# A change to a kernel

A Trainium2 kernel in raw Bass. Each change is traced through the code before it is run; then its result is given, and at the end why.

## The inputs

From the reference program:

~~~python
D_MODEL = 1024
BATCH = 1
SEQ = 1024
DEPTH = 2
DEC_BATCH = 1
DEC_SEQ = 32
PAST_LEN = 2048
CHUNK = 64
A_HEADS = 4
A_HEAD_DIM = 64
A_WIDTH = A_HEADS * A_HEAD_DIM
A_CHUNK = 128
B_HEADS = 8
B_KV_HEADS = 2
HEAD_DIM = 64
B_WIDTH = B_HEADS * HEAD_DIM
B_KV_WIDTH = B_KV_HEADS * HEAD_DIM
IDX_HEADS = 4
IDX_DIM = 64
TOPK_MAX = 256
Q_BLOCK = 128
ROPE_THETA = 10000.0
C_GROUPS = 4
C_WIDTH = 256
CONV_WIDTH = 31
MIX_WIDTH = A_WIDTH + B_WIDTH + C_WIDTH
D_FF = -(-(8 * D_MODEL) // (3 * 256)) * 256
N_MOD = 6
EPS = 1e-6
IN_SIZES = (2 * A_WIDTH, B_WIDTH, B_KV_WIDTH, B_KV_WIDTH, IDX_HEADS * IDX_DIM, IDX_DIM, IDX_HEADS, 2 * C_WIDTH)
N_IN = 2 * A_WIDTH + B_WIDTH + 2 * B_KV_WIDTH + IDX_HEADS * IDX_DIM + IDX_DIM + IDX_HEADS + 2 * C_WIDTH
kernel_name = 'hybrid_streaming_encoder_step'
_drawn_inputs = setup_inputs
def setup_inputs(seed: int = 0) -> dict:
    key = jax.random.key(seed)
    kk = jax.random.split(key, 26)
    nrm = lambda k, shape, s: jax.random.normal(k, shape, jnp.float32) * s
    return {
        'x_prompt': nrm(kk[0], (BATCH, SEQ, D_MODEL), 1.0),
        'x_sample': nrm(kk[1], (DEC_BATCH, DEC_SEQ, D_MODEL), 1.0),
        'cache_k': nrm(kk[2], (DEPTH, DEC_BATCH, PAST_LEN, B_KV_HEADS, HEAD_DIM), 1.0),
        'cache_v': nrm(kk[3], (DEPTH, DEC_BATCH, PAST_LEN, B_KV_HEADS, HEAD_DIM), 1.0),
        'cache_kidx': nrm(kk[4], (DEPTH, DEC_BATCH, PAST_LEN, IDX_DIM), 1.0),
        'state_conv': nrm(kk[5], (DEPTH, DEC_BATCH, CONV_WIDTH - 1, C_WIDTH), 0.5),
        'c_prompt': nrm(kk[6], (BATCH, D_MODEL), 1.0),
        'c_sample': nrm(kk[7], (DEC_BATCH, D_MODEL), 1.0),
        'w_ada': nrm(kk[8], (DEPTH, D_MODEL, N_MOD * D_MODEL), 0.5 * D_MODEL ** -0.5),
        'b_ada': nrm(kk[9], (DEPTH, N_MOD * D_MODEL), 0.01),
        'g_norm1': 1.0 + nrm(kk[10], (DEPTH, D_MODEL), 0.01),
        'g_norm2': 1.0 + nrm(kk[11], (DEPTH, D_MODEL), 0.01),
        'w_in': nrm(kk[12], (DEPTH, D_MODEL, N_IN), D_MODEL ** -0.5),
        'w_spatial': nrm(kk[13], (DEPTH, A_HEADS, A_CHUNK, A_CHUNK), A_CHUNK ** -0.5),
        'b_spatial': 1.0 + nrm(kk[14], (DEPTH, A_HEADS, A_CHUNK), 0.1),
        'w_dw': nrm(kk[15], (DEPTH, CONV_WIDTH, C_WIDTH), CONV_WIDTH ** -0.5),
        'b_dw': nrm(kk[16], (DEPTH, C_WIDTH), 0.01),
        'g_cnorm': 1.0 + nrm(kk[17], (DEPTH, C_WIDTH), 0.01),
        'w_out': nrm(kk[18], (DEPTH, MIX_WIDTH, D_MODEL), MIX_WIDTH ** -0.5),
        'w_gate': nrm(kk[19], (DEPTH, D_MODEL, D_FF), D_MODEL ** -0.5),
        'w_up': nrm(kk[20], (DEPTH, D_MODEL, D_FF), D_MODEL ** -0.5),
        'w_down': nrm(kk[21], (DEPTH, D_FF, D_MODEL), D_FF ** -0.5),
        'g_final': 1.0 + nrm(kk[22], (D_MODEL,), 0.01),
    }
def setup_inputs(seed=0):
    import zlib
    import numpy as np
    out = dict(_drawn_inputs(seed))
    spreads = {}
    factors = {'b_ada': 3.325,
     'g_norm1': 4.915,
     'g_norm2': 8.0,
     'b_spatial': 3.802,
     'b_dw': 8.0,
     'g_cnorm': 8.0,
     'g_final': 5.646}
    for name, (base, spread) in spreads.items():
        noise = np.random.default_rng([zlib.crc32(name.encode()), seed]).standard_normal(out[name].shape)
        drawn = base * np.exp(spread * noise) if base else spread * noise
        out[name] = __import__('jax').numpy.asarray(drawn.astype(out[name].dtype))
    for name, factor in factors.items():
        out[name] = (out[name] * factor).astype(out[name].dtype)
    return out
~~~

## The kernel

This version passes the check below. Parts that the changes do not touch are left out, as marked.

~~~python
from contextlib import ExitStack
import numpy as np
import concourse.bass as bass
from concourse import mybir
ALU = mybir.AluOpType
ACT = mybir.ActivationFunctionType
AX = mybir.AxisListType
F32 = mybir.dt.float32
F32R = mybir.dt.float32r
BF16 = mybir.dt.bfloat16
U32 = mybir.dt.uint32
P = 128
D = 1024
KD = D // P
SEQ, DEC, PAST = 1024, 32, 2048
TOK = SEQ + DEC
NT, TW = 3, TOK // 3
DEPTH = 2
HD = 64
QB = SEQ // P
FF = 22
GROUPS = (6, 5, 6, 5)
# ... lines 23 to 25 left out
CB = 32
HPB = 1 + SEQ // CB + 2
HPW = HPB * CB
# ... lines 29 to 32 left out
SEARCHED = list(range(2, QB))
WIDTHS = [(i + 1) * P for i in SEARCHED] + [SAMPLE_KEYS]
SC_AT = [sum(WIDTHS[:n]) for n in range(len(WIDTHS) + 1)]
NSRCH = len(WIDTHS)
BITS = 31
PAIRS_IN = {4: (0, 7), 5: (7, 14), 6: (14, 20)}
# ... lines 39 to 42 left out
ST_GATE, ST_SAMPLED, ST_CONV = 0, 2, 3
# ... lines 44 to 60 left out
OUT_STRIPS = 8
ROTATED = [S_KIW, S_QI0, S_QI1, S_K, S_Q0, S_Q1, S_Q2, S_Q3]
COPIED = [S_CA0, S_CG0, S_CA1, S_CG1, S_AV0, S_AV1, S_AU0, S_AU1, S_V]
FIRST_OUT = IN_STRIPS
FIRST_FF = FIRST_OUT + OUT_STRIPS
STRIPS = FIRST_FF + 2 * FF + len(GROUPS) * KD
# ... lines 67 to 73 left out
V_G1, V_G2, V_BADA, V_BDW, V_GCN, V_BS = 0, 8, 16, 64, 128, 130
V_COLS = 386
# ... lines 76 to 82 stand in the diff
        self.sem, self.per_layer, self.first = sem, per_layer, first
    def at(self, l, n):
        assert not isinstance(n, int) or isinstance(l, int) or n + self.first > 0
        return l * self.per_layer + (n + self.first)
def build(nc, a, o):
    a, o = dict(a), dict(o)
    with ExitStack() as ctx:
        def signal(name, per_layer, first=0):
            return Signal(ctx.enter_context(nc.semaphore(name)), per_layer, first)
        base = nc.sbuf_base + (-nc.sbuf_base) % 64
        end = nc.sbuf_usable_end
        def place(name, off, shape, dt):
            size = int(np.prod(shape[1:])) * (2 if dt == BF16 else 4)
            assert base + off + size <= end, (name, base + off + size - end)
            return nc.alloc_sbuf_tensor_at(name, shape, dt, offset=base + off)
        X_O = 0
        H_O = X_O + KD * TILE
        RING_O = H_O + 2 * KD * TILE
        R_O = RING_O + 5 * 4096
# ... lines 102 to 119 left out
        w_ada0 = [place(f"w_ada0_{s}", o, [P, 4, D], F32) for s, o in enumerate((H_O, H_O + 16384, R_O, R_O + 16384))]
# ... lines 121 to 127 left out
        assert CW_O + CONV_SLOTS * 4096 <= R_O + 6 * TILE
        ada_row = [place(f"ada_row{s}", R_O + 8 * TILE + s * 2048, [2, 4 * P], F32) for s in range(2)]
        qi = place("qi", R_O + 6 * TILE, [P, 2, TOK], F32)
        ki = place("ki", R_O + 8 * TILE, [P, TOK], F32)
        notsel = place("notsel", R_O + 6 * TILE, [P, SC_AT[-1]], BF16)
        SC_O = R_O + 9 * TILE
        score = place("score", SC_O, [P, SC_AT[-1]], F32)
        kcache = place("kcache", SC_O, [P, PAST], F32)
        vcache = place("vcache", SC_O + PAST * 4, [P, PAST // P, 2, P], F32)
        Z_O = SC_O + SC_AT[-1] * 4
        swapped = place("swapped", Z_O, [P, TOK], F32)
        wiT = place("wiT", Z_O + ZB, [P, TOK], F32)
        co = place("co", Z_O + ZB, [P, SEQ // CB + 1, CB], F32)
        st_tmp = place("st_tmp", Z_O + ZB, [P, TOK], F32)
        rank = place("rank", Z_O, [P, SEQ], F32)
        rank_samp = place("rank_samp", SC_O, [P, SAMPLE_KEYS], F32)
        CS_O = Z_O + 2 * ZB
# ... lines 145 to 151 stand in the diff
        sumsq = place("sumsq", H_O + (KD + 7) * TILE, [P, TOK], F32)
        rstd = place("rstd", R_O + 3 * TILE, [P, TOK], F32)
        xn = [place(f"xn{s}", R_O + (4 + s) * TILE, [P, TOK], F32) for s in range(2)]
        hf = [place(f"hf{s}", R_O + (6 + s) * TILE, [P, TOK], F32) for s in range(2)]
        m_hi = place("m_hi", R_O, [P, KD, TOK], F32R)
        m_lo = place("m_lo", R_O + KD * TILE, [P, KD, TOK], F32R)
        a_hi = place("a_hi", R_O, [P, GROUPS[0], TOK], F32R)
        a_lo = place("a_lo", R_O + GROUPS[0] * TILE, [P, GROUPS[0], TOK], F32R)
        silu = place("silu", R_O + 2 * GROUPS[0] * TILE, [P, TOK], F32)
        act_f = place("act_f", R_O + (2 * GROUPS[0] + 1) * TILE, [P, TOK], F32)
        at = [CS_O + 2 * TILE]
        def small(name, shape, dt):
            t = place(name, at[0], shape, dt)
# ... lines 165 to 171 stand in the diff
        qi_samp = small("qi_samp", [P, 2 * DEC], F32)
        ones_r = small("ones_r", [P, P], F32R)
        neg_ident = small("neg_ident", [P, 4, P], BF16)
        neg_fold = small("neg_fold", [DEC, 4, DEC], BF16)
        notsel_diag = small("notsel_diag", [P, P], BF16)
        fold = small("fold", [P, DEC], F32)
        wsel = small("wsel", [P, DEC], F32)
        wcol = small("wcol", [P, 1], F32)
        wi = small("wi", [P, QB + 1, 4], F32)
        cond_in = small("cond_in", [P, KD, 2], F32)
        cond = small("cond", [P, KD, 2], F32)
        mod_raw = small("mod_raw", [P, 2, 48], F32)
# ... lines 184 to 189 stand in the diff
        relu = probs
        s_sgn = small("s_sgn", [P, NSRCH], F32)
        s_rank = small("s_rank", [P, NSRCH], F32)
        s_need = small("s_need", [P, NSRCH], F32)
        s_thr = small("s_thr", [P, NSRCH], U32)
        s_cand = small("s_cand", [P, NSRCH], U32)
        s_cnt = small("s_cnt", [P, NSRCH], F32)
# ... lines 197 to 203 stand in the diff
        mean_w = con[:, C_MEAN:C_MEAN + P]
        def tiles3(bank):
# ... lines 206 to 208 left out
        def stat_parts(s):
            if s == ST_SAMPLED:
                return [(src[:, :, SEQ:TOK], st_tmp[:, at:at + 2 * DEC].rearrange("p (a b) -> p a b", a=2),
                         ps[:, 6, at:at + 2 * DEC].rearrange("p (a b) -> p a b", a=2)) for src, at in ((gv, 0), (cy, 2 * DEC))]
            src = gv[:, s - ST_GATE, 0:SEQ] if s < ST_SAMPLED else cy[:, s - ST_CONV, 0:SEQ]
            return [(src.rearrange("p (a b) -> p a b", a=2), st_tmp[:, 0:SEQ].rearrange("p (a b) -> p a b", a=2), ps[:, 6:8, :])]
        DMA = 16
        const_loaded = signal("const_loaded", 0)
        x_loaded = signal("x_loaded", 0)
        consts_made = signal("consts_made", 0)
        cond_ready = signal("cond_ready", 0)
        vec_loaded = signal("vec_loaded", DMA)
        rot_loaded = signal("rot_loaded", DMA)
        wsp_loaded = signal("wsp_loaded", DMA)
# ... lines 223 to 236 stand in the diff
        rms_summed = signal("rms_summed", 2)
        rstd_ready = signal("rstd_ready", 2)
# ... lines 239 to 241 left out
        w_loaded = signal("w_loaded", STRIPS * DMA)
        w_hi_ready = signal("w_hi_ready", STRIPS)
        w_ready = signal("w_ready", STRIPS, 1)
        w_used = signal("w_used", STRIPS, 2)
# ... lines 246 to 253 left out
        ki_twice = signal("ki_twice", DMA)
        ki_stored = signal("ki_stored", DMA)
# ... lines 256 to 307 left out
        silu_ready = signal("silu_ready", FF, 1)
        act_ready = signal("act_ready", FF, 1)
        a_hi_ready = signal("a_hi_ready", FF)
        a_ready = signal("a_ready", FF)
        x_fed = signal("x_fed", len(GROUPS) * KD, 1)
# ... lines 313 to 315 left out
        G_STRIP = [FIRST_FF + 2 * sum(GROUPS[:g]) + g * KD for g in range(len(GROUPS))]
# ... lines 317 to 319 left out
        DOTS = [(n, i, c, min(512, (i + 1) * P - c), hp) for n, i in enumerate(SEARCHED)
# ... lines 321 to 323 left out
        def settle(eng):
            eng.sem_inc(carried.sem, 1)
# ... lines 326 to 328 left out
        def _(sp):
            sp.dma_start(con[:], a["consts"]).then_inc(const_loaded.sem, 16)
# ... lines 331 to 342 stand in the diff
                    settle(sp)
                    sp.dma_start(w_raw[:, 0:nk, :], src).then_inc(w_loaded.sem, 16)
                def load_ada(m, slot):
                    sp.wait_ge(ada_used.sem, ada_used.at(l, m - 1))
                    settle(sp)
                    sp.dma_start(w_ada[slot][:], a["w_ada"][l, m]).then_inc(ada_loaded[slot].sem, 16)
                load_strip(0, a["w_in"][l, 0])
                sp.wait_ge(x_fed.sem, x_fed.at(l, 0))
                sp.wait_ge(ada_used.sem, ada_used.at(l, 0))
                settle(sp)
                sp.dma_start(vec[:], a["vec"][l]).then_inc(vec_loaded.sem, 16)
# ... lines 354 to 360 left out
                for j in range(IN_STRIPS):
# ... lines 362 to 383 left out
                    if j == 9:
# ... lines 385 to 387 left out
                        sp.dma_start(o["cs"][l], hp[:, :, HPW - CW + 1:HPW]).then_inc(conv_stored.sem, 16)
# ... lines 389 to 405 left out
                def bring_back(d):
                    sp.dma_start(x[:, d, :], a["x"][:, d, :] if l == 0 else a["xs"][:, d, :]).then_inc(x_back[d // 4].sem, 16)
# ... lines 408 to 413 stand in the diff
                settle(sp)
                sp.dma_start(kcache[:], a["kcache"][l]).then_inc(kv_cached.sem, 16)
# ... lines 416 to 419 left out
                for j in range(1, OUT_STRIPS):
                    load_strip(FIRST_OUT + j, a["w_out"][l, j])
                    if j == 1:
                        sp.wait_ge(c_ready.sem, c_ready.at(l, 2))
                        settle(sp)
                        for d in range(4, KD):
# ... lines 426 to 433 stand in the diff
                            load_strip(G_STRIP[g] + e, a["w_up"][l, G_BLOCK[g], e])
                    with sp.Fori(1, nf) as f:
# ... lines 436 to 446 left out
            for i in range(KD):
                sp.wait_ge(h_hi_ready.sem, h_hi_ready.at(DEPTH, i + 1))
# ... lines 449 to 451 left out
            for done in (ki_stored, kv_stored, av_stored, conv_stored):
                sp.wait_ge(done.sem, done.at(DEPTH, 0))
        @block.gpsimd
        def _(pool):
            for l in range(DEPTH):
                def split_lo(j, slot):
                    pool.wait_ge(w_hi_ready.sem, w_hi_ready.at(l, j + 1))
                    nc.gpsimd.tensor_tensor(w_lo[slot][:], w_raw[:], w_hi[slot][:].bitcast(F32), ALU.subtract)\
                        .then_inc(w_ready.sem, 1)
                def rotate(n):
                    j = ROTATED[n]
                    rows = 64 if j == S_KIW else P
                    dst = ki[0:64, :] if j == S_KIW else qi[:, j - S_QI0, :] if j <= S_QI1 else k[:] if j == S_K else q[:, j - S_Q0, :]
                    pool.wait_ge(z_rot.sem, z_rot.at(l, n + 1))
                    nc.gpsimd.tensor_tensor(swapped[0:rows, :], swapped[0:rows, :], cossin[0:rows, 1, :], ALU.mult).then_inc(z_sin.sem, 1)
                    pool.wait_ge(z_sin.sem, z_sin.at(l, n + 1))
                    nc.gpsimd.tensor_tensor(dst, dst, swapped[0:rows, :], ALU.add).then_inc((idx_rot if n < 3 else kv_rot).sem, 1)
# ... lines 469 to 475 left out
                for j in range(2, IN_STRIPS):
# ... lines 477 to 479 left out
                    if j == S_QI1 + 2:
                        pool.wait_ge(wsp_loaded.sem, wsp_loaded.at(l, 16))
                        settle(pool)
                        nc.gpsimd.affine_select(out=wsp[:], in_=wsp[:], compare_op=ALU.is_ge, fill=0.0, base=0,
                                                pattern=[[0, 4], [1, P]], channel_multiplier=-1).then_inc(wsp_masked.sem, 1)
                    if j - 2 in (S_CG0, S_CG1):
                        m = (S_CG0, S_CG1).index(j - 2)
                        pool.wait_ge(z_act.sem, z_act.at(l, COPIED.index(j - 2) + 1))
                        for dst, t0, n in ((HP0, 0, SEQ), (HPS, SEQ, DEC)):
                            last = nc.gpsimd.tensor_tensor(hp[:, m, dst:dst + n], hp[:, m, dst:dst + n], sg[:, t0:t0 + n], ALU.mult)
                        last.then_inc(hp_ready.sem, 1)
                rotate(6)
                rotate(7)
# ... lines 493 to 498 stand in the diff
                        split_lo(n * 2 + (FIRST_OUT + 2 + e), e)
        @block.scalar
        def _(act):
            def power(dst, src, exponent, bias, scale, view=lambda v: v):
                nc.scalar.activation(view(dst), src, ACT.Ln, bias=bias, scale=scale)
                act.drain()
                return nc.scalar.activation(dst, dst, ACT.Exp, scale=exponent)
            def square(kk, e):
                nc.scalar.activation(sq[e][:], x[:, kk, :], ACT.Square).then_inc(sq_ready.sem, 1)
            def norm(l, which, final=False):
                c0 = KD * which
                if which == 0 and not final:
                    split_hi(l, 0, 0)
                nc.scalar.preload_act_table_set(LN_EXP)
                act.wait_ge(rms_summed.sem, rms_summed.at(l, which + 1))
                power(rstd[:], tiles3(3), -0.5, eps[:, 0:1], 1.0 / D, as3).then_inc(rstd_ready.sem, 1)
                for kk in range(KD):
# ... lines 516 to 524 left out
                    if kk == 0 and which == 0:
                        act.wait_ge(mod_ready.sem, mod_ready.at(l, 1))
                    for c, (t0, t1) in enumerate(((0, SEQ), (SEQ, TOK))):
                        nc.scalar.activation(hf[kk % 2][:, t0:t1], xn[kk % 2][:, t0:t1], ACT.Identity,
                                             bias=mod[:, 3 * which, kk, c:c + 1], scale=gain[:, which, kk, c:c + 1])
                    act.drain()
                    nc.scalar.copy(h_hi[:, kk, :], hf[kk % 2][:]).then_inc(h_hi_ready.sem, 1)
            def split_hi(l, j, slot):
                act.wait_ge(w_loaded.sem, w_loaded.at(l, (j + 1) * 16))
                if isinstance(j, int) and j == FIRST_OUT:
                    act.wait_ge(w_used.sem, w_used.at(l, j))
                else:
                    act.wait_ge(w_used.sem, w_used.at(l, j - 1))
                nc.scalar.copy(w_hi[slot][:], w_raw[:]).then_inc(w_hi_ready.sem, 1)
            def square_fed(l, kk, n, e):
                act.wait_ge(x_fed.sem, x_fed.at(l, n))
                act.wait_ge(sq_taken.sem, sq_taken.at(l, kk + (KD - 1)))
                square(kk, e)
            act.wait_ge(const_loaded.sem, 32)
            nc.scalar.activation(cond[:], cond_in[:], ACT.Silu).then_inc(cond_ready.sem, 1)
            def ada_row_out(n):
                act.wait_ge(ada0_pe.sem, n + 1)
                if n >= 2:
# ... lines 548 to 567 stand in the diff
                norm(l, 0)
                split_hi(l, 1, 1)
# ... lines 570 to 575 left out
                def count(step, scores):
                    act.wait_ge(cand_ready.sem, cand_ready.at(l, step + 1))
                    for n in scores:
                        rows = P if n < PSRCH else DEC
                        last = nc.scalar.activation(notsel[0:rows, SC_AT[n]:SC_AT[n + 1]],
                                                    score[0:rows, SC_AT[n]:SC_AT[n + 1]], ACT.Sign, scale=-1.0,
                                                    bias=s_cand[0:rows, n:n + 1].bitcast(F32),
                                                    accum_out=s_cnt[0:rows, n:n + 1])
# ... lines 584 to 600 left out
                for j in range(IN_STRIPS):
                    bank = strip_bank(j)
                    if j == S_KIW:
                        act.wait_ge(w_used.sem, w_used.at(l, j + 1))
                        nc.scalar.copy(as3(wiT[64:68, :]), ps[64:68, bank:bank + NT, 0:TW]).then_inc(wi_rows.sem, 1)
                    if j in COPIED:
                        act.wait_ge(w_used.sem, w_used.at(l, j + 1))
                        if j in (S_CA0, S_CA1):
# ... lines 609 to 613 left out
                            nc.scalar.copy(hp[:, m, HPS:HPW], ps[:, bank + 2, SEQ - 2 * TW:TW]).then_inc(z_act.sem, 1)
# ... lines 615 to 620 left out
                        else:
                            dst = {S_AV0: gv[:, 0, :], S_AV1: gv[:, 1, :], S_AU0: gu[:, 0, :], S_AU1: gu[:, 1, :]}[j]
                            nc.scalar.activation(as3(dst), tiles3(bank), ACT.Gelu).then_inc(z_act.sem, 1)
# ... lines 624 to 668 left out
                for t, (i, kb) in enumerate(S_UNITS):
# ... lines 670 to 672 left out
                            searched += 1
                    if kb < SEARCH_BESIDE.get(i, 0):
# ... lines 675 to 680 stand in the diff
                for t, (c, w) in enumerate(SAMPLE_CHUNKS):
                    rows = min(P, w)
# ... lines 683 to 687 left out
                for kk in range(KD):
                    if kk == KD - 4:
                        for m in range(2):
                            act.wait_ge(st_done.sem, st_done.at(l, ST_CONV + m + 1))
                            nc.scalar.activation(mix[:, 6 + m, :], cy[:, m, :], ACT.Silu,
                                                 scale=vec[:, V_GCN + m:V_GCN + m + 1]).then_inc(c_ready.sem, 1)
# ... lines 694 to 696 left out
                with act.Fori(0, KD // 2) as d:
                    for e in range(2):
                        split_hi(l, d * 2 + (FIRST_OUT + 2 + e), e)
                        act.wait_ge(x_mixed.sem, x_mixed.at(l, d * 2 + (e + 1)))
# ... lines 701 to 708 stand in the diff
                        act.wait_ge(w_used.sem, w_used.at(l, j + 1))
                        act.wait_ge(act_ready.sem, act_ready.at(l, f + G_BLOCK[g]))
                        nc.scalar.activation(as3(silu[:]), tiles3(0), ACT.Silu).then_inc(silu_ready.sem, 1)
                        split_hi(l, j + 2, 0)
                        act.wait_ge(act_ready.sem, act_ready.at(l, f + (G_BLOCK[g] + 1)))
                        act.wait_ge(x_fed.sem, x_fed.at(l, KD * g))
# ... lines 715 to 724 left out
            act.wait_ge(x_fed.sem, x_fed.at(DEPTH, 0))
            norm(DEPTH, 0, final=True)
        @block.tensor
        def _(pe):
            def rms(l, which):
                pe.wait_ge(sumsq_ready.sem, sumsq_ready.at(l, which + 1))
# ... lines 731 to 734 left out
            def strip(l, j, slot, bank, nk, hi, lo, k_ready=None, beside=None):
                pe.wait_ge(w_ready.sem, w_ready.at(l, j + 1))
                for kk in range(nk):
                    if k_ready is not None:
                        pe.wait_ge(k_ready[0].sem, k_ready[0].at(l, k_ready[1] + kk + 1))
                    for p, (wt, mv) in enumerate(((w_hi, hi), (w_hi, lo), (w_lo, hi))):
# ... lines 741 to 744 left out
                    if kk == nk - 1:
                        last.then_inc(w_used.sem, 1)
# ... lines 747 to 750 left out
            pe.wait_ge(consts_made.sem, 1)
            def turn_ada(n):
                pe.wait_ge(ada0_row.sem, n + 1)
                for e in range(4):
                    m = 4 * n + e
                    last = nc.tensor.matmul(ps[:, 7, 2 * m:2 * m + 2], ada_row[n % 2][:, e * P:(e + 1) * P], ident[0:2, 0:2],
# ... lines 757 to 768 stand in the diff
                    turn_ada(n - 1)
            turn_ada(ADA_PE - 1)
            for l in range(DEPTH):
# ... lines 772 to 836 left out
                for j in range(IN_STRIPS):
# ... lines 838 to 848 left out
                    def beside(kk):
                        if j in PAIRS_IN:
                            first, end = PAIRS_IN[j]
# ... lines 852 to 865 left out
                    if j == S_QI1:
                        pe.wait_ge(mod_ready.sem, mod_ready.at(l, 1))
# ... lines 868 to 900 left out
                def selection(i, c0, w):
                    if i in SEARCHED:
                        s0 = SC_AT[SEARCHED.index(i)]
# ... lines 904 to 1027 left out
                for g, nf in enumerate(GROUPS):
                    with pe.Fori(0, nf) as f:
                        for e, taken in enumerate((silu_ready, act_ready)):
                            pe.wait_ge(x_fed.sem, x_fed.at(l, KD * g))
# ... lines 1032 to 1034 left out
                    with pe.Fori(0, KD // 2) as d:
                        for e in range(2):
                            pe.wait_ge(x_fed.sem, x_fed.at(l, d * 2 + (KD * g + e - 1)))
                            strip(l, d * 2 + (G_STRIP[g] + 2 * nf + e), e, 3 * e, nf, a_hi, a_lo,
                                  (a_ready, G_BLOCK[g]) if e == 0 else None)
            rms(DEPTH, 0)
        @block.vector
        def _(dve):
            def norm(l, which, final=False):
# ... lines 1044 to 1050 stand in the diff
                        if kk >= 2:
                            dve.wait_ge(h_hi_ready.sem, h_hi_ready.at(l, c0 + kk - 1))
                        nc.vector.tensor_tensor(xn[kk % 2][:], x[:, kk, :], rstd[:], ALU.mult).then_inc(xn_ready.sem, 1)
# ... lines 1054 to 1057 left out
            def add_square(value, e):
                dve.wait_ge(sq_ready.sem, value)
                nc.vector.tensor_tensor(sumsq[:], sumsq[:], sq[e][:], ALU.add).then_inc(sq_taken.sem, 1)
                dve.drain()
            def modulate(w, m):
                for c in range(2):
                    last = nc.vector.scalar_tensor_tensor(out=junk[:] if c == 0 else w, in0=w, scalar=1.0,
                                                          in1=cond_row[:, c, :], op0=ALU.mult, op1=ALU.mult,
                                                          accum_out=mod_raw[:, c, bass.ds(m, 1)])
                return last
            def next_layer(l, f, c):
                slot = c % 2
# ... lines 1070 to 1090 stand in the diff
            nc.vector.memset(w_raw[:], 0.0)
            nc.vector.tensor_copy(ones_r[:], ones)
            for b in range(4):
                nc.vector.tensor_scalar(neg_ident[:, b, :], ident, -BIG, None, ALU.mult)
                nc.vector.tensor_scalar(neg_fold[:, b, :], ident[0:DEC, 0:DEC], -BIG, None, ALU.mult)
                nc.vector.tensor_copy(fold[DEC * b:DEC * (b + 1), :], ident[DEC * b:DEC * (b + 1), DEC * b:DEC * (b + 1)])
# ... lines 1097 to 1115 stand in the diff
                                  ps[:, 7, 0:8 * ADA_PE].rearrange("p (m c) -> p c m", c=2)).then_inc(ada_used.sem, 2)
            dve.drain()
            cos = cossin[:, 0, :]
            swap_pairs = [i ^ 1 for i in range(32)]
            for l in range(DEPTH):
                norm(l, 0)
                def rotate(bank, rows, dst, before):
                    z = ps[0:rows, bank:bank + NT, 0:TW]
                    nc.vector.tensor_tensor(as3(dst), z, as3(cos[0:rows, :]), ALU.mult)
# ... lines 1125 to 1127 left out
                def count(out_col, n, scalar, compare):
                    rows = P if n < NSRCH - 1 else DEC
                    nc.vector.tensor_scalar(notsel[0:rows, SC_AT[n]:SC_AT[n + 1]], score[0:rows, SC_AT[n]:SC_AT[n + 1]],
                                            scalar, None, compare, ALU.add, accum_out=out_col[0:rows, n:n + 1])
# ... lines 1132 to 1171 left out
                def finish_search(n0, n1):
                    for n in range(n0, n1):
                        if n in ON_ACT:
                            rows = P if n < PSRCH else DEC
                            nc.vector.tensor_scalar(notsel[0:rows, SC_AT[n]:SC_AT[n + 1]], score[0:rows, SC_AT[n]:SC_AT[n + 1]],
                                                    s_thr[0:rows, n:n + 1].bitcast(F32), None, ALU.is_gt, ALU.add,
                                                    accum_out=s_cnt[0:rows, n:n + 1])
# ... lines 1179 to 1225 left out
                def take_conv(group):
# ... lines 1227 to 1233 left out
                    nc.vector.tensor_tensor(co[:, n:n + 1, c:c + 8].rearrange("p b c -> p c b"), made[:, :, n + 1:n + 2],
                                            bias, ALU.add).then_inc(conv_taken.sem, 1)
# ... lines 1236 to 1244 left out
                for j in range(IN_STRIPS):
                    bank = strip_bank(j)
                    if j in ROTATED:
                        dve.drain()
                        dve.wait_ge(w_used.sem, w_used.at(l, j + 1))
# ... lines 1250 to 1257 left out
                    if j == S_QI1:
# ... lines 1259 to 1267 left out
                        nc.vector.tensor_scalar(wsel[:], fold[:], wcol[:, 0:1], None, ALU.mult).then_inc(wi_ready.sem, 1)
# ... lines 1269 to 1284 left out
                    if j == 6:
                        for sn, i in enumerate(SEARCHED):
                            s0 = SC_AT[sn] + i * P + 64
# ... lines 1288 to 1290 left out
                    if j + 1 == SAMPLE_IN:
                        for c, (c0, w) in enumerate(samp_chunks):
                            dve.wait_ge(samp_sum.sem, samp_sum.at(l, c + 1))
                            s0 = SC_AT[NSRCH - 1] + c0
                            nc.vector.tensor_copy(score[0:DEC, s0:s0 + w], ps[0:DEC, 7, 0:w]).then_inc(samp_taken.sem, 1)
# ... lines 1296 to 1317 left out
                for m in range(2):
# ... lines 1319 to 1329 left out
                    nc.vector.tensor_tensor(mix[:, m, :], mix[:, m, :], gu[:, m, :], ALU.mult).then_inc(gated.sem, 1)
# ... lines 1331 to 1375 left out
                for i in range(QB):
                    if i + 1 < QB:
# ... lines 1378 to 1388 left out
                        elif i >= 2:
                            select(i, score[:, 0:WIDTHS[i]]).then_inc(sel_ready.sem, 1)
                            assert SC_AT[i] >= WIDTHS[i]
# ... lines 1392 to 1395 left out
                for c, (c0, w) in enumerate(SAMPLE_CHUNKS):
# ... lines 1397 to 1400 left out
                nc.vector.tensor_reduce(smax_s[:, :, N_SL], smax_s[:, :, 0:N_SL], AX.X, ALU.max)
                dve.drain()
# ... lines 1403 to 1408 stand in the diff
                        .then_inc(m_ready.sem, 1)
                def add_gated(which, d, bank, done):
                    for c, dst, src in (
# ... lines 1412 to 1414 left out
                        last = nc.vector.scalar_tensor_tensor(out=dst, in0=src, scalar=mod[:, which, d, c:c + 1],
                                                              in1=dst, op0=ALU.mult, op1=ALU.add)
# ... lines 1417 to 1422 left out
                with dve.Fori(0, KD // 2) as d:
                    for e in range(2):
                        dve.wait_ge(w_used.sem, w_used.at(l, d * 2 + (FIRST_OUT + e + 1)))
# ... lines 1426 to 1428 left out
                for g, nf in enumerate(GROUPS):
                    with dve.Fori(0, nf) as f:
                        dve.wait_ge(w_used.sem, w_used.at(l, f * 2 + (G_STRIP[g] + 2)))
                        dve.wait_ge(silu_ready.sem, silu_ready.at(l, f + (G_BLOCK[g] + 1)))
                        nc.vector.tensor_tensor(as3(act_f[:]), as3(silu[:]), tiles3(3), ALU.mult).then_inc(act_ready.sem, 1)
                        dve.wait_ge(a_hi_ready.sem, a_hi_ready.at(l, f + (G_BLOCK[g] + 1)))
# ... lines 1435 to 1442 stand in the diff
                        nc.vector.memset(sumsq[:], 0.0)
                        dve.drain()
                    with dve.Fori(0, KD // 2) as d:
                        for e in range(2):
                            dve.wait_ge(w_used.sem, w_used.at(l, d * 2 + (G_STRIP[g] + 2 * nf + e + 1)))
                            add_gated(5, d * 2 + e, 3 * e, x_fed)
# ... lines 1449 to 1451 left out
            norm(DEPTH, 0, final=True)
# ... lines 1453 to 1464 left out
def kernel(**inputs):
# ... lines 1466 to 1488 left out
    vec = np.concatenate([
# ... lines 1490 to 1519 left out
        "w_ada0": strips(A["w_ada"], KD)[0, 0:4 * ADA_PE].reshape(4 * ADA_PE, P, D),
# ... lines 1521 to 1543 left out
    kk = got["k"].reshape(DEPTH, 2, HD, TOK)[:, :, back].transpose(0, 3, 1, 2)
# ... lines 1545 to 1551 left out
~~~

## The check

Each version is built for the chip and then run in the instruction-level simulator with its race detector on. The run must end, and the outputs must be finite and agree with the reference within bounds. A version can fail by a data race, a semaphore race, a deadlock, NaN or inf, wrong values, a read of memory that it has not written, or a refusal by the build. The simulator fills memory that was never written with NaN and refuses most reads of bytes that still belong to an earlier tile.

## Change 1, to the kernel above

~~~diff
--- before.py
+++ after.py
@@ -76,7 +76,9 @@
 C_ID, C_ONES, C_MEAN, C_WK, C_GF, C_NSD = 0, P, 2 * P, 3 * P, 3 * P + 4 * NSRCH, 3 * P + 4 * NSRCH + 8
 C_COLS = C_NSD + P
 TILE = TOK * 4
-ADA_PE, ADA_DVE = 8, 4
+ADA_PE, ADA_DVE = 3, 1
+ADA_FIRST = 4 * (ADA_PE + ADA_DVE)
+ADA_SLOTS, ADA_FROM = 3, 3
 ZB = 4352
 class Signal:
     def __init__(self, sem, per_layer, first=0):
@@ -145,7 +147,9 @@
         cossin = place("cossin", CS_O, [P, 2, TOK], F32)
         negmax = place("negmax", CS_O, [P, 8, P], F32R)
         recip = place("recip", CS_O + 4096, [64, 2, 512], F32)
-        cond_row = place("cond_row", Z_O, [P, 2, D], F32)
+        ada_later = [place(f"ada_later{s}", o, [P, D], F32)
+                     for s, o in enumerate((X_O, X_O + 4096, X_O + 4 * TILE + 2 * HPW * 4))]
+        ada_prod = [place(f"ada_prod{s}", X_O + 8192 + s * 4096, [P, D], F32) for s in range(2)]
         w_ada = [place(f"w_ada{s}", CS_O + s * 4096, [P, D], F32) for s in range(2)]
         junk = place("junk", Z_O - 4 * D, [P, D], F32)
         sq = [place(f"sq{s}", H_O + (KD + 5 + s) * TILE, [P, TOK], F32) for s in range(2)]
@@ -165,7 +169,6 @@
             at[0] += int(np.prod(shape[1:])) * (2 if dt == BF16 else 4)
             at[0] += -at[0] % 32
             return t
-        print("FREE", base, end, end-base-at[0], at[0])
         vec = small("vec", [P, V_COLS], F32)
         con = small("con", [P, C_COLS], F32)
         q_samp = small("q_samp", [P, 4 * DEC], F32)
@@ -184,6 +187,7 @@
         mod = small("mod", [P, 6, KD, 2], F32)
         gain = small("gain", [P, 2, KD, 2], F32)
         eps = small("eps", [P, 1], F32)
+        cond_row = small("cond_row", [P, 2, D], F32)
         smax2 = small("smax2", [P, 2, 2, 8], F32)
         smax_s = small("smax_s", [P, 2, N_SL + 1], F32)
         probs = [small(f"probs{s}", [P, 2, 512], F32) for s in range(2)]
@@ -197,7 +201,6 @@
         s_keep = small("s_keep", [P, NSRCH], U32)
         s_bit = small("s_bit", [P, 1], U32)
         s_tmp = small("s_tmp", [P, NSRCH], F32)
-        print("FREE AFTER SMALL", end-base-at[0], at[0], SC_AT[-1]*4, CS_O)
         ps = ctx.enter_context(nc.psum_tensor("ps", [P, 8, 512], F32))
         ident = con[:, C_ID:C_ID + P]
         ones = con[:, C_ONES:C_ONES + P]
@@ -223,14 +226,16 @@
         wsp_masked = signal("wsp_masked", 1)
         ada0_loaded = [signal(f"ada0_loaded{s}", 0) for s in range(4)]
         ada0_pe = signal("ada0_pe", 0)
-        ada0_dve = signal("ada0_dve", 0)
         ada0_row = signal("ada0_row", 0)
         ada0_turned = signal("ada0_turned", 0)
-        row_loaded = signal("row_loaded", DMA, DMA)
-        row_ready = signal("row_ready", 1, 1)
+        row_loaded = signal("row_loaded", 0)
+        row_ready = signal("row_ready", 0)
+        later_loaded = [signal(f"later_loaded{s}", 0) for s in range(ADA_SLOTS)]
+        later_times = signal("later_times", 0)
+        later_used = signal("later_used", 0)
         ada_loaded = [signal(f"ada_loaded{s}", 24 * DMA) for s in range(2)]
         ada_used = signal("ada_used", 48, 2)
-        mod_ready = signal("mod_ready", 1)
+        mod_ready = signal("mod_ready", 2)
         sq_ready = signal("sq_ready", 2 * KD, KD)
         sq_taken = signal("sq_taken", 2 * KD, KD)
         sumsq_ready = signal("sumsq_ready", 2)
@@ -331,12 +336,7 @@
             sp.dma_start(cond_in[:], a["cond"]).then_inc(const_loaded.sem, 16)
             sp.dma_start(x[:], a["x"]).then_inc(x_loaded.sem, 16)
             sp.dma_start(cond_row[:], a["cond_row"]).then_inc(row_loaded.sem, 16)
-            for n in range(ADA_DVE):
-                if n >= 2:
-                    sp.wait_ge(ada0_dve.sem, n - 1)
-                m = 4 * (ADA_PE + n)
-                sp.dma_start(w_ada0[n % 2][:], a["w_ada"][DEPTH - 1, m:m + 4].rearrange("m p k -> p m k"))\
-                    .then_inc(ada0_loaded[n % 2].sem, 16)
+            sp.dma_start(w_ada0[0][:], a["w_ada"][DEPTH - 1, 4 * ADA_PE:ADA_FIRST].rearrange("m p k -> p m k")).then_inc(ada0_loaded[0].sem, 16)
             for l in range(DEPTH):
                 def load_strip(j, src, nk=KD):
                     sp.wait_ge(w_ready.sem, w_ready.at(l, j))
@@ -408,6 +408,13 @@
                 sp.wait_ge(gated.sem, gated.at(l, 2))
                 sp.wait_ge(av_stored.sem, av_stored.at(l, 16))
                 settle(sp)
+                if l == 0:
+                    for m in range(ADA_FIRST, 48):
+                        n = m - ADA_FIRST
+                        if n >= ADA_SLOTS:
+                            sp.wait_ge(later_used.sem, n - ADA_SLOTS + 1)
+                        sp.dma_start(ada_later[n % ADA_SLOTS][:], a["w_ada"][DEPTH - 1, m]).then_inc(later_loaded[n % ADA_SLOTS].sem, 16)
+                    sp.wait_ge(later_used.sem, 48 - ADA_FIRST)
                 for d in range(4):
                     bring_back(d)
                 sp.wait_ge(sel_ready.sem, sel_ready.at(l, NSRCH))
@@ -426,8 +433,6 @@
                             bring_back(d)
                 for e in range(2):
                     load_strip(FIRST_FF + e, a["w_up"][l, 0, e])
-                sp.wait_ge(w_used.sem, w_used.at(l, FIRST_FF))
-                sp.dma_start(cond_row[:], a["cond_row"]).then_inc(row_loaded.sem, 16)
                 for g, nf in enumerate(GROUPS):
                     if g:
                         for e in range(2):
@@ -493,6 +498,16 @@
                 split_lo(FIRST_OUT, 0)
                 pool.wait_ge(w_used.sem, w_used.at(l, IN_STRIPS))
                 nc.gpsimd.memset(vaug[:, :, :, HD:P], 1.0).then_inc(vaug_ones.sem, 1)
+                if l == 0:
+                    for n in range(48 - ADA_FIRST):
+                        m = ADA_FIRST + n
+                        pool.wait_ge(later_loaded[n % ADA_SLOTS].sem, (n // ADA_SLOTS + 1) * 16)
+                        w = ada_later[n % ADA_SLOTS]
+                        if n >= 2:
+                            pool.wait_ge(later_used.sem, n - 1)
+                        for c, dst in enumerate((ada_prod[n % 2], w)):
+                            last = nc.gpsimd.tensor_tensor(dst[:], w[:], cond_row[:, c, :], ALU.mult)
+                        last.then_inc(later_times.sem, 1)
                 split_lo(FIRST_OUT + 1, 1)
                 with pool.Fori(0, (STRIPS - FIRST_OUT - 2) // 2) as n:
                     for e in range(2):
@@ -548,20 +563,16 @@
                     act.wait_ge(ada0_turned.sem, n - 1)
                 nc.scalar.copy(ada_row[n % 2][:], ps[0:2, n % 2, :]).then_inc(ada0_row.sem, 1)
             for n in range(ADA_PE):
-                if n >= 2:
-                    ada_row_out(n - 2)
-                act.dma_start(w_ada0[2 + n % 2][:], a["w_ada0"][4 * n:4 * n + 4].rearrange("m p k -> p m k"))\
-                    .then_inc(ada0_loaded[2 + n % 2].sem, 16)
-                if n == 1:
-                    act.wait_ge(consts_made.sem, 1)
-                    act.wait_ge(x_loaded.sem, 16)
-                    for kk in range(KD):
-                        if kk >= 2:
-                            act.wait_ge(sq_taken.sem, kk - 1)
-                        square(kk, kk % 2)
-                    act.wait_ge(row_loaded.sem, 16)
-                    nc.scalar.activation(cond_row[:], cond_row[:], ACT.Silu).then_inc(row_ready.sem, 1)
-            for n in range(ADA_PE - 2, ADA_PE):
+                act.dma_start(w_ada0[1 + n][:], a["w_ada0"][4 * n:4 * n + 4].rearrange("m p k -> p m k")).then_inc(ada0_loaded[1 + n].sem, 16)
+            act.wait_ge(consts_made.sem, 1)
+            act.wait_ge(x_loaded.sem, 16)
+            for kk in range(KD):
+                if kk >= 2:
+                    act.wait_ge(sq_taken.sem, kk - 1)
+                square(kk, kk % 2)
+            act.wait_ge(row_loaded.sem, 16)
+            nc.scalar.activation(cond_row[:], cond_row[:], ACT.Silu).then_inc(row_ready.sem, 1)
+            for n in range(ADA_PE):
                 ada_row_out(n)
             for l in range(DEPTH):
                 act.wait_ge(x_fed.sem, x_fed.at(l, 0))
@@ -675,6 +686,12 @@
                         count(searched, [PSRCH])
                         searched += 1
                     exponentials(t, P, PLACE["S", t], 512)
+                    if l == 0 and 0 <= t - ADA_FROM < 48 - ADA_FIRST:
+                        n = t - ADA_FROM
+                        act.wait_ge(later_times.sem, n + 1)
+                        for c, src in enumerate((ada_prod[n % 2], ada_later[n % ADA_SLOTS])):
+                            last = nc.scalar.activation(src[:], src[:], ACT.Copy, accum_out=mod_raw[:, c, ADA_FIRST + n:ADA_FIRST + n + 1])
+                        last.then_inc(later_used.sem, 1)
                     if kb == i:
                         reciprocals(i, t + 1, 2, 512)
                 assert searched == 2 * BITS
@@ -701,8 +718,6 @@
                         act.wait_ge(sq_taken.sem, sq_taken.at(l, d * 2 + (e - 1)))
                         square(d * 2 + e, e)
                 norm(l, 1)
-                act.wait_ge(row_loaded.sem, row_loaded.at(l, 16))
-                nc.scalar.activation(cond_row[:], cond_row[:], ACT.Silu).then_inc(row_ready.sem, 1)
                 for g, nf in enumerate(GROUPS):
                     with act.Fori(0, nf) as f:
                         j = f * 2 + G_STRIP[g]
@@ -757,12 +772,12 @@
                                             start=True, stop=True)
                 last.then_inc(ada0_turned.sem, 1)
             for n in range(ADA_PE):
-                pe.wait_ge(ada0_loaded[2 + n % 2].sem, (n // 2 + 1) * 16)
+                pe.wait_ge(ada0_loaded[1 + n].sem, 16)
                 if n >= 2:
                     pe.wait_ge(ada0_row.sem, n - 1)
                 for kk in range(KD):
                     last = nc.tensor.matmul(ps[0:2, n % 2, :], cond[:, kk, :],
-                                            w_ada0[2 + n % 2][:, :, kk * P:(kk + 1) * P],
+                                            w_ada0[1 + n][:, :, kk * P:(kk + 1) * P],
                                             start=(kk == 0), stop=(kk == KD - 1))
                 last.then_inc(ada0_pe.sem, 1)
                 if n >= 1:
@@ -1044,7 +1059,10 @@
                 c0 = KD * which
                 dve.sem_inc(sumsq_ready.sem, 1)
                 if which == 0 and not final:
-                    modulation(l)
+                    dve.wait_ge(vec_loaded.sem, vec_loaded.at(l, 16))
+                    modulation(l, 0, 0, 2)
+                    if l:
+                        modulation(l, 1, 2, 6)
                 dve.wait_ge(rstd_ready.sem, rstd_ready.at(l, which + 1))
                 for kk in range(KD + 1):
                     if kk < KD:
@@ -1070,21 +1088,18 @@
                 dve.wait_ge(ada_loaded[slot].sem, ada_loaded[slot].at(l, (f + (c // 2 + 1)) * 16))
                 modulate(w_ada[slot][:], f * 2 + c).then_inc(ada_used.sem, 1)
                 dve.drain()
-            def modulation(l):
-                dve.wait_ge(vec_loaded.sem, vec_loaded.at(l, 16))
-                b_ada = vec[:, V_BADA:V_BADA + 48].rearrange("p (s k) -> p s k", s=6)
+            def modulation(l, which, s0, s1):
+                b_ada = vec[:, V_BADA + KD * s0:V_BADA + KD * s1].rearrange("p (s k) -> p s k", k=KD)
                 for c in range(2):
-                    nc.vector.tensor_tensor(mod[:, :, :, c], mod_raw[:, c, :].rearrange("p (s k) -> p s k", s=6), b_ada,
-                                            ALU.add)
+                    nc.vector.tensor_tensor(mod[:, s0:s1, :, c], mod_raw[:, c, KD * s0:KD * s1].rearrange("p (s k) -> p s k", k=KD),
+                                            b_ada, ALU.add)
                 dve.drain()
-                for which, g0 in enumerate((V_G1, V_G2)):
-                    for c in range(2):
-                        last = nc.vector.scalar_tensor_tensor(out=gain[:, which, :, c], in0=mod[:, 3 * which + 1, :, c],
-                                                              scalar=1.0, in1=vec[:, g0:g0 + KD], op0=ALU.add, op1=ALU.mult)
+                g0 = (V_G1, V_G2)[which]
+                for c in range(2):
+                    last = nc.vector.scalar_tensor_tensor(out=gain[:, which, :, c], in0=mod[:, 3 * which + 1, :, c],
+                                                          scalar=1.0, in1=vec[:, g0:g0 + KD], op0=ALU.add, op1=ALU.mult)
                 last.then_inc(mod_ready.sem, 1)
             dve.wait_ge(const_loaded.sem, 32)
-            for passed in (x_fed, w_ready, w_used, w_used, silu_ready, act_ready):
-                dve.sem_inc(passed.sem, 1)
             nc.vector.memset(eps[:], EPS)
             nc.vector.memset(score[:], 0.0)
             nc.vector.memset(s_cnt[:], 0.0)
@@ -1097,19 +1112,17 @@
             nc.vector.tensor_copy(notsel_diag[:], con[:, C_NSD:C_NSD + P])
             dve.drain()
             dve.sem_inc(consts_made.sem, 1)
+            for passed in (x_fed, w_ready, w_used, w_used, silu_ready, act_ready):
+                dve.sem_inc(passed.sem, 1)
             dve.wait_ge(x_loaded.sem, 16)
             nc.vector.memset(sumsq[:], 0.0)
             dve.drain()
             for kk in range(KD):
                 add_square(kk + 1, kk % 2)
             dve.wait_ge(row_ready.sem, 1)
-            for n in range(ADA_DVE):
-                dve.wait_ge(ada0_loaded[n % 2].sem, (n // 2 + 1) * 16)
-                for e in range(4):
-                    last = modulate(w_ada0[n % 2][:, e], 4 * (ADA_PE + n) + e)
-                    if e < 3:
-                        dve.drain()
-                last.then_inc(ada0_dve.sem, 1)
+            dve.wait_ge(ada0_loaded[0].sem, 16)
+            for e in range(4):
+                modulate(w_ada0[0][:, e], 4 * ADA_PE + e)
                 dve.drain()
             dve.wait_ge(ada0_turned.sem, ADA_PE)
             nc.vector.tensor_copy(mod_raw[:, :, 0:4 * ADA_PE],
@@ -1403,6 +1416,9 @@
                 dve.wait_ge(st_ready.sem, st_ready.at(l, N_S))
                 spread(2, smax_s[:, :, N_SL])
                 output(QB, 3, DEC, SEQ, TOK)
+                if l == 0:
+                    dve.wait_ge(later_used.sem, 48 - ADA_FIRST)
+                    modulation(l, 1, 2, 6)
                 for kk in range(KD):
                     dve.wait_ge(m_hi_ready.sem, m_hi_ready.at(l, kk + 1))
                     nc.vector.tensor_tensor(m_lo[:, kk, :], mix[:, kk, :], m_hi[:, kk, :].bitcast(F32), ALU.subtract)\
@@ -1435,8 +1451,6 @@
                         nc.vector.tensor_tensor(a_lo[:, f, :], act_f[:], a_hi[:, f, :].bitcast(F32), ALU.subtract)\
                             .then_inc(a_ready.sem, 1)
                         dve.drain()
-                        if g == 0:
-                            dve.wait_ge(row_ready.sem, row_ready.at(l, 1))
                         for e in range(2):
                             next_layer(l, f, G_ADA[g] + e)
                     if g == len(GROUPS) - 1:
~~~

### Trace

1. Hunks in order.
- Constants: `ADA_PE, ADA_DVE = 3, 1`, `ADA_FIRST` = 16, `ADA_SLOTS, ADA_FROM = 3, 3`.
- Placement: `cond_row` leaves Z_O and becomes a `small`; `ada_later` (3 slots) and `ada_prod` (2) lie over X. The prints go.
- Signals: `ada0_dve` is removed; `later_loaded`, `later_times` and `later_used` are new; `mod_ready` has 2 per layer; `row_loaded` and `row_ready` fire once.
- SP prologue: one DMA into `w_ada0[0]`. SP layer 0: 32 DMAs after `gated` and `av_stored`. The reload of `cond_row` and its `w_used` wait are removed.
- Pool: 32 pairs of products. ACT: prologue reordered, a pair of accumulating copies per S unit, second Silu removed.
- PE: `w_ada0[1 + n]`. DVE: `modulation` is split, the initial `sem_inc` group moves, one group is modulated, a late `modulation(l, 1, 2, 6)` is added, and the `row_ready` wait in the loop is removed.

2. Space. Does 8192 more bytes fit? X is 33792, H 67584, ring 20480, so R_O = 121856. SC_O = 121856 + 38016 = 159872. `SAMPLE_KEYS` is left out; PAST + DEC = 2080 gives SC_AT[-1] = 4224 + 2080 = 6304, or 25216 bytes. Z_O = 185088, CS_O = 193792, smalls start at 202240. Old smalls: 1568+2208+512+256+512+1024+256+256+128+128+32+160+64+64+384+384+128+32+128+64+8192, then eight of 32 and `s_bit` 32, about 16768, ending at 219008. The new end is 227200. The Trainium skill's page on SBUF gives 224 KiB active, 229376 bytes, and about 208 KiB after the descriptor scratch. The old end already exceeds 212992 and passed, so the scratch is not fully deducted here. Slack is about 2176 bytes minus the base, which is not printed. This stays a small risk.

3. Prologue weights. `w_ada0` has four slots: DVE takes 0, PE takes 1, 2, 3, each loaded once, so no reuse exists. Slots 0 and 1 end at H_O+32768; `sq` starts at H_O+54912. Slots 2 and 3 end at R_O+32768; `ada_row` starts at R_O+33792. PE n=2 waits `ada0_row` 1 before rewriting bank 0. ACT n=2 waits `ada0_pe` 3 and `ada0_turned` 1 before rewriting `ada_row[0]`; PE does turn 0 before matmul group 2 finishes. No cycle. Columns 0..11 come from bank 7, 0:24; DVE writes 12..15.

4. Overwriting those slots. `rstd` at R_O+12672 covers parts of slots 2 and 3. ACT reaches it after `ada0_pe` 3. `h_hi` covers slot 0 only after `mod_ready.at(0, 1)`, behind DVE's `modulate`. `xn` on DVE follows `ada0_turned` 3. Closed.

5. Moved increments. SP no longer waits `ada0_dve`, so `load_strip(0, ...)` could come early. Does it race `memset(w_raw[:], 0.0)`? It waits `w_ready.at(0, 0)` = 1, and that increment now stands after `dve.drain()` and `consts_made`. Closed. ACT and PE wait `consts_made` before anything needing the others. The vec load still waits `ada_used` 2, incremented only by the final `mod_raw` copy.

6. Initial reads of `cond_row`. DMA, then ACT waits `row_loaded` 16, Silu in place, `row_ready` 1, then DVE. Pool never waits `row_ready`. Is its read ordered? It has waited `z_rot`, which DVE raises after its own `row_ready` wait. Nobody rewrites `cond_row`, so the later reads in `next_layer` stay valid.

7. Addresses over X. `ada_later` 0 and 1 take X+0..8192, `ada_prod` X+8192..16384, below X+4*TILE = 16896. These are behind `gated.at(l, 2)` and `av_stored`, the very guard under which `bring_back` d=0..3 may overwrite the same bytes. Slot 2: HPW = 35*32 = 1120, so it starts at 16896+8960 = 25856 and ends at 29952, beyond an `hp` of 8960 bytes if `hp` starts at 4*TILE. The placement of `hp` and the occupant of this gap are left out (lines 102 to 119). `cy`, 8448 bytes, cannot fit in the 7936 remaining. No printed line puts a live tensor there.

8. Slot ring, n = 0, 3, 16, 31. SP n=3 waits `later_used` 1, so slot 0's reader n=0 is done; n=16 waits 14; n=31 waits 29. Pool n=3 waits `later_loaded[0]` 32; n=16 (slot 1) waits 96; n=31 (slot 1) waits 176: slot 1 carries n=1,4,...,31, eleven loads, 176. Each slot has its own semaphore and its reload waits for the use, so the warning about two DMAs in flight on one semaphore is met. Pool n=16 waits `later_used` 15, so n=14's `ada_prod[0]` is free.

9. Pool pair. The first instruction reads `w` and writes `ada_prod`; the second reads and writes `w`. Could one Q7 core run ahead? Each core works on its own 16 partitions, so the hazard is inside one core and on the chip likely follows its order; the Trainium skill's GPSIMD page warns only about partitions of a different core. Semaphore completion covers all eight cores. All operands are SBUF, so Pool is legal.

10. ACT. Units for QB=8 are 36 if every kb ≤ i is listed; t = 3..34 gives n = 0..31, all 32. `mod_raw[:, c, 16+n]` receives sums over 1024 of w*silu(cond), what `modulate` sums. Does `accum_out` add onto unwritten bytes? `count` reuses `s_cnt` across 31 steps with no clear in its printed lines, so it replaces. Copy is in every table set, so Exp is not disturbed.

11. Deadlock. ACT at t=3 waits Pool, Pool waits SP, SP waits DVE's `gated` 2. DVE produces `gated` before its attention loop over QB, and nothing printed there needs unit 3. Pool, stalled before `split_lo(FIRST_OUT + 1, 1)`, is not needed sooner: SP loads that strip only in its loop after `kcache`. SP waits `later_used` 32 before `bring_back` and the kcache load; kcache serves the sample chunks, which ACT takes after S_UNITS. Unit 34 needs neither. No cycle.

12. `bring_back` after. d=0..3 follow `later_used` 32, whose last increment is ACT's last access. d=4..7 come after that on SP. Closed.

13. Modulation. Layer 0: `modulation(0, 0, 0, 2)` reads columns 0..15, all written. DVE then waits `later_used` 32 and reads 16..47. Of mod 2..5, 4 is first read in `modulation` and 2 and 5 by `add_gated`, on DVE after a drain, and 3 by ACT in `norm(l, 1)`, which consumes `xn` from DVE issued later. `mod_ready`: 1, 2, then 3, 4; `at(1, 1)` = 3 is the increment after `gain[:, 0]`. For layer 1 the columns come from `next_layer`. `vec` for layer 1 loads after `x_fed.at(1, 0)`, past the late read.

14. Removed `w_used.at(l, FIRST_FF)` wait. Could `w_ada` at CS_O load over `negmax`/`recip`? SP first passes `load_strip(FIRST_FF + 1)`, which needs strip FIRST_FF split, hence out strips used, hence the whole of `mix` built. Those readers are finished. Closed.

15. Weighing. No fault follows from the printed lines. The riskiest new access is the write of `ada_later` over X during attention, closed for slots 0 and 1 by `sp.wait_ge(gated.sem, gated.at(l, 2))` and `av_stored`; slot 2 rests on a hidden layout. Space is second, with roughly 2 KiB minus the base left. The forecast is that the version passes.

Verdict before the run: it passes the check (chance of passing: 75 in 100).

### Result

The version passed the check.

## Why change 1 passed

A near version failed with a data race:

~~~text
RaceCondition: Single-core race (core 0)
WRITE(w_raw_61) without proper synchronization with prior op WRITE(w_raw_61) that updates w_loaded to 16, but this WRITE only waited on w_loaded >= 0. The prior op is SDMA packets on HWDGE queue of SP (qSPDynamicHW) engines 0,1,2,3,4,5,6,7,8,9,10,11,12,13,14,15 (#5 on engine 0).
Prior Instruction I-160 :  SP DMACopy out=[dt.float32@w_raw_61_set:[[1024, 128], [1, 1024]]] in=[dt.float32@in_w_in_set:[[1024, 128], [1, 1024]]] queue=qSPDynamicHW mode=Copy oob_is_err=True cce_op=AluOpType.bypass single_packet=False ant_dge_precooked=True  update:S[w_loaded]+=16
[cut]
~~~

From that version to this one:

~~~diff
--- before.py
+++ after.py
@@ -1101,6 +1101,4 @@
                 last.then_inc(mod_ready.sem, 1)
             dve.wait_ge(const_loaded.sem, 32)
-            for passed in (x_fed, w_ready, w_used, w_used, silu_ready, act_ready):
-                dve.sem_inc(passed.sem, 1)
             nc.vector.memset(eps[:], EPS)
             nc.vector.memset(score[:], 0.0)
@@ -1115,4 +1113,6 @@
             dve.drain()
             dve.sem_inc(consts_made.sem, 1)
+            for passed in (x_fed, w_ready, w_used, w_used, silu_ready, act_ready):
+                dve.sem_inc(passed.sem, 1)
             dve.wait_ge(x_loaded.sem, 16)
             nc.vector.memset(sumsq[:], 0.0)
~~~

The easiest place to break was the first weight load. In the kernel before the change, SP's prologue ran `sp.wait_ge(ada0_dve.sem, n - 1)` for n = 2 and 3. DVE raises `ada0_dve` only after its setup memsets, so `load_strip(0, ...)` could not start early.

The change removes that wait. What remains is `sp.wait_ge(w_ready.sem, w_ready.at(l, j))`, which is 1 at l = 0, j = 0, and DVE itself supplies that 1 through the `passed` loop.

In the near version the loop stands before `nc.vector.memset(w_raw[:], 0.0)`. SP could then start its DMA into `w_raw` while DVE had not yet cleared it. The message names I-160, SP's DMA from `w_in` into `w_raw` that takes `w_loaded` to 16, and a later WRITE that waited only for `w_loaded >= 0`. That WRITE is not named, but apart from SP's own loads the memset is the only write to `w_raw` in the printed lines, and it is the one that the moved loop now follows.

In this version the loop follows `dve.drain()` and `dve.sem_inc(consts_made.sem, 1)`, so the 1 arrives after the memset has finished. The rule comes from the message and the code: two writes to the same bytes of one buffer, one by an engine and one by another engine's DMA, need a wait between them. An increment that frees a buffer must follow the freeing engine's last write to it.

On a chip. No chip run of this version is shown, and a pass in the simulator leaves that open.

The trace in hindsight. The forecast was right. Step 5 decided it: it names the DMA, the memset, the value 1 and the drain. It credits the lost `ada0_dve` wait correctly, though step 15 ranks `ada_later` as riskiest and omits `w_raw`.

Step 5 is false in one phrase, "incremented only by the final `mod_raw` copy": `next_layer` also has `.then_inc(ada_used.sem, 1)`. That comes later on DVE, so the first 2 is still the copy's. Step 14's "hence out strips used" holds only for the first seven: `split_hi` of strip FIRST_FF waits `w_used.at(l, j - 1)`, which leaves the last out strip open. Its conclusion stands, since one used out strip already needs the whole of `mix`.

Step 2's total rests on a guessed `SAMPLE_KEYS` and the unprinted base; the pass settles that it fits. Left-out lines also carry step 4 (`h_hi`), step 6 (the `z_rot` increment), step 7 (`hp`), step 10 (36 units) and step 11 ("Unit 34 needs neither"). The pass settles these only in the simulator.

To carry over. When a change removes a wait from a queue's prologue, find the next wait before its first write to each shared buffer, and check that the increment meeting it comes after the other engine's initial memset of that buffer has drained.
